# A change to a kernel

A Trainium2 kernel in Tile for eight cores. Each change is traced through the code before it is run; then its result is given, and at the end why.

## The inputs

From the reference program:

~~~python
D_MODEL = 1024
BATCH = 1
SEQ = 1024
DEPTH = 1
D_MIX = 2 * D_MODEL
D_SSM = D_MIX // 2
SSM_HEAD_DIM = 64
SSM_HEADS = D_SSM // SSM_HEAD_DIM
SSM_GROUPS = 2
SSM_HEADS_PER_GROUP = SSM_HEADS // SSM_GROUPS
D_STATE = 128
D_CONV = 5
CHUNK = 128
D_XBC = D_SSM + 2 * SSM_GROUPS * D_STATE
D_ATTN = D_MIX - D_SSM
ATTN_HEADS = 8
ATTN_HEAD_DIM = D_ATTN // ATTN_HEADS // 2
ATTN_V_DIM = 2 * ATTN_HEAD_DIM
Q_BLOCK = 128
D_IN_PROJ = D_SSM + D_XBC + 2 * SSM_HEADS + 4 * D_ATTN
ALPHA = (2.0 * DEPTH) ** 0.25
BETA = (8.0 * DEPTH) ** -0.25
LN_EPS = 1e-5
RMS_EPS = 1e-5
kernel_name = "hybrid_ssd_diffattn_deepnorm_encoder"
_first_inputs = setup_float32
_narrow_inputs = setup_float32
~~~

The reference program's inputs, by name, type and shape, before any split over the cores:

~~~text
x: bfloat16 [1, 1024, 1024]
ln_emb_g: bfloat16 [1024]
ln_emb_b: bfloat16 [1024]
w_in: bfloat16 [1, 1024, 6688]
conv_w: bfloat16 [1, 5, 1536]
conv_b: bfloat16 [1, 1536]
A_log_fwd: bfloat16 [1, 16]
A_log_bwd: bfloat16 [1, 16]
dt_bias_fwd: bfloat16 [1, 16]
dt_bias_bwd: bfloat16 [1, 16]
D_skip: bfloat16 [1, 16]
ssm_norm_g: bfloat16 [1, 1024]
lambda_q1: bfloat16 [1, 64]
lambda_k1: bfloat16 [1, 64]
lambda_q2: bfloat16 [1, 64]
lambda_k2: bfloat16 [1, 64]
subln_g: bfloat16 [1, 128]
w_out: bfloat16 [1, 2048, 1024]
ln_g: bfloat16 [1, 1024]
ln_b: bfloat16 [1, 1024]
~~~

## The kernel

This version passes the check below.

~~~python
import numpy as np
import ml_dtypes
import concourse.bass as bass
from concourse import mybir
from concourse.libnrt import PhysicalAddress, get_dma_mask_from_physical, logical_to_physical_core_id
AF = mybir.ActivationFunctionType
ALU = mybir.AluOpType
AX = mybir.AxisListType
BF = mybir.dt.bfloat16
F32 = mybir.dt.float32
ALLC = ("core_a", "core_b", "hbm")
GROUPS = [list(range(8))]
ALPHA = 2.0 ** 0.25
EPS = 1e-5
LAM_INIT = 0.8 - 0.6
GUARD = 3600.0
def input_shard_spec():
    return {
        "x": (None, ALLC, None),
        "A_log_fwd": (None, ALLC),
        "A_log_bwd": (None, ALLC),
        "dt_bias_fwd": (None, ALLC),
        "dt_bias_bwd": (None, ALLC),
        "D_skip": (None, ALLC),
    }
def _const_tables():
    pos = np.arange(1024)
    blk, off = pos // 128, pos % 128
    qrow = np.zeros((64, 1024), np.float32)
    for i in range(8):
        ind = (blk == i).astype(np.float32)
        qrow[i] = ind
        qrow[8 + i] = ind
        qrow[16 + i] = ind * off
    krow = np.zeros((8, 64, 1024), np.float32)
    dtile = np.zeros((8, 128, 128), np.float32)
    ar = np.arange(128)
    for h in range(8):
        slope = 2.0 ** -(h + 1)
        for i in range(8):
            s = np.sign(i - blk).astype(np.float32)
            krow[h, i] = -slope * s * 128 * (i - blk)
            krow[h, 8 + i] = slope * s * off
            krow[h, 16 + i] = -slope * s
        krow[h, 32:40] = 1.0
        dtile[h] = -slope * np.abs(ar[:, None] - ar[None, :])
    up = (ar[:, None] <= ar[None, :]).astype(np.float32)
    lo = (ar[:, None] >= ar[None, :]).astype(np.float32)
    misc = np.concatenate([np.eye(128, dtype=np.float32), up, lo, ((ar[:, None] % 32) == np.arange(8)[None, :]).astype(np.float32)], axis=1)
    b = ml_dtypes.bfloat16
    return qrow.astype(b), krow.astype(b), dtile.astype(b), misc.astype(b), np.concatenate([np.eye(128, dtype=np.float32), up, lo, np.ones((128, 128), np.float32)], axis=1)
def kernel(tc, ins, outs):
    nc = tc.nc
    out = outs[0]
    qrow_n, krow_n, dtile_n, misc_n, miscf_n = _const_tables()
    qrow_d = nc.inline_tensor(qrow_n, name="c_qrow")
    krow_d = nc.inline_tensor(krow_n, name="c_krow")
    dtile_d = nc.inline_tensor(dtile_n, name="c_dtile")
    misc_d = nc.inline_tensor(misc_n, name="c_misc")
    miscf_d = nc.inline_tensor(miscf_n, name="c_miscf")
    scr = nc.dram_tensor("scr_rows", [32, 128], F32)
    x, w_in, w_out = ins["x"], ins["w_in"], ins["w_out"]
    pid = nc.sync.partition_id()
    grp = pid // 4
    vpid = nc.vector.partition_id()
    import contextlib
    with contextlib.ExitStack() as st:
        pool = st.enter_context(tc.sbuf_pool(name="sb", bufs=1))
        wk = st.enter_context(tc.sbuf_pool(name="wk", bufs=2))
        pa = st.enter_context(tc.psum_pool(name="pa", bufs=2))
        pb = st.enter_context(tc.psum_pool(name="pb", bufs=4))
        st.enter_context(nc.allow_non_contiguous_dma(reason="column slices"))
        st.enter_context(nc.allow_low_precision(reason="bf16 kernel"))
        SHARE = {"res0": "xt", "xac": "pT1",  "xt": "xt", "E": "g8b", "sq2": "pT0", "us": "g2", "R0": "ga4", "R1": "ga5","R2":"ga6","R3":"ga7", "fin0": "pT1", "zt": "pT0", "fin1": "pT0", "hw": "g4a", "H0": "g4a", "H1": "wxs", "wbc": "g4b", "wqk": "g4c", "xe": "g4b", "usq": "g4c",
                 "bca": "g8", "rows": "g8", "dg": "g4d", "cbm": "g4d", "wtm": "g6", "yt": "g6", "cbr": "g4d", "xp": "g2", "u": "g2", "uT": "g2c", "xsT": "g2c", "yT": "g2c"}
        def T(name, shape, dt=BF):
            return pool.tile(shape, dt, name=name, tag=SHARE.get(name, name))
        def PA(dt=F32):
            return pa.tile([128, 1024], dt, name="psa", tag="A")
        def PB(shape, dt=F32):
            return pb.tile(shape, dt, name="psb", tag="B")
        ms = tc.manual_schedule()
        st.enter_context(ms)
        xt = T("xt", [128, 1024])
        nc.sync.dma_start(out=xt[:, 0:512], in_=x[0, :, 0:512])
        nc.scalar.dma_start(out=xt[:, 512:1024], in_=x[0, :, 512:1024])
        smr = T("smr", [64, 128])
        nc.scalar.dma_start(out=smr[0:8, :], in_=ins["ln_emb_g"][:].rearrange("(k p) -> k p", p=128))
        nc.scalar.dma_start(out=smr[8:16, :], in_=ins["ln_emb_b"][:].rearrange("(k p) -> k p", p=128))
        cmisc = T("cmisc", [128, 392])
        nc.scalar.dma_start(out=cmisc[:], in_=misc_d[:, :])
        ident, upm, lom = cmisc[:, 0:128], cmisc[:, 128:256], cmisc[:, 256:384]
        bmask = cmisc[:, 384:392]
        smc = T("smc", [32, 128])
        def wslice(col, n=128):
            return w_in[0, :, bass.ds(col, n)].rearrange("(k p) c -> p k c", p=128)
        wxs = T("wxs", [128, 8, 128])
        nc.sync.dma_start(out=wxs[:], in_=wslice(1024 + 128 * pid))
        wbc = T("wbc", [128, 8, 256])
        nc.sync.dma_start(out=wbc[:, :, 0:128], in_=wslice(2048 + 128 * grp))
        nc.sync.dma_start(out=wbc[:, :, 128:256], in_=wslice(2304 + 128 * grp))
        for j, col in enumerate((128 * pid, 1024 + 128 * grp, 1280 + 128 * grp)):
            nc.sync.dma_start(out=smc[5 * j:5 * j + 5, :], in_=ins["conv_w"][0, :, bass.ds(col, 128)])
            nc.sync.dma_start(out=smc[15 + j:16 + j, :], in_=ins["conv_b"][0:1, bass.ds(col, 128)])
        neghalf = T("neghalf", [128, 8], F32)
        nc.gpsimd.memset(neghalf[:], -0.5)
        zt = T("zt", [128, 512])
        nc.vector.memset(zt[:], 0.0)
        hTs = [T("hT%d" % q, [128, 10, 2, 128]) for q in range(4)]
        for q in range(4):
            nc.gpsimd.memset(hTs[q][:, 0, :, 126:128], 0.0)
            nc.gpsimd.memset(hTs[q][:, 9, :, 0:2], 0.0)
        va = T("va", [128, 8, 130])
        nc.gpsimd.memset(va[:, :, 128:130], 1.0)
        oq = T("oq", [128, 4])
        nc.gpsimd.memset(oq[:], 0.0)
        nc.gpsimd.memset(oq[:, 0:1], 1.0)
        nc.gpsimd.memset(oq[:, 3:4], 1.0)
        mx32 = T("mx32", [32, 32], F32)
        nc.gpsimd.memset(mx32[:], 0.0)
        xp = T("xp", [128, 1028])
        nc.gpsimd.memset(xp[:, 0:2], 0.0)
        nc.gpsimd.memset(xp[:, 1026:1028], 0.0)
        def rsqrt(dst, src, n, scale):
            tmp = wk.tile([128, n], F32, name="rs_t%d" % n)
            nc.vector.tensor_scalar(tmp[:], src, scale, EPS, op0=ALU.mult, op1=ALU.add)
            nc.gpsimd.tensor_tensor(dst, tmp[:], neghalf[:, 0:n], op=ALU.pow)
        st1 = T("st1", [128, 2, 6], F32)
        mv1 = T("mv1", [128, 2], F32)
        rs1 = T("rs1", [128, 1], F32)
        for i in range(2):
            nc.vector.bn_stats(st1[:, i, :], xt[:, i * 512:(i + 1) * 512])
        nc.vector.bn_aggr(mv1[:], st1[:].rearrange("p a b -> p (a b)"))
        rsqrt(rs1[:], mv1[:, 1:2], 1, 1.0)
        xn = T("xn", [128, 1024])
        hTr = [T("hTr%d" % q, [128, 2, 128]) for q in range(4)]
        pwm = PA()
        for i in range(10):
            nc.tensor.matmul(pwm[:, 0:512], lhsT=zt[:, 0:128], rhs=zt[:], start=True, stop=True)
        pgb = PA(BF)
        nc.tensor.transpose(pgb[:, 0:16], smr[0:16, :], ident[0:16, 0:16])
        gb = T("gb", [128, 16], F32)
        nc.scalar.copy(gb[:], pgb[:, 0:16])
        ptx = [PB([128, 256], BF) for q in range(4)]
        for s in range(2):
            nc.vector.tensor_scalar(xn[:, s * 512:(s + 1) * 512], xt[:, s * 512:(s + 1) * 512], mv1[:, 0:1], rs1[:], op0=ALU.subtract, op1=ALU.mult)
        for k in range(8):
            nc.tensor.transpose(ptx[k // 2][:, (k % 2) * 128:(k % 2) * 128 + 128], xn[:, k * 128:(k + 1) * 128], ident)
        for k in (0, 1, 4, 5):
            nc.vector.tensor_scalar(hTr[k // 2][:, k % 2, :], ptx[k // 2][:, (k % 2) * 128:(k % 2) * 128 + 128], gb[:, k:k + 1], gb[:, 8 + k:9 + k], op0=ALU.mult, op1=ALU.add)
        for k in (2, 3, 6, 7):
            nc.scalar.activation(hTr[k // 2][:, k % 2, :], ptx[k // 2][:, (k % 2) * 128:(k % 2) * 128 + 128], AF.Identity, bias=gb[:, 8 + k:9 + k], scale=gb[:, k:k + 1])
        nc.scalar.preload_act_table_set("silu_and_others")
        NCH = 4
        ch = [hTs[s][:, 1:9, :, :].rearrange("p r k t -> p r (k t)") for s in range(NCH)]
        with tc.collective(replica_groups=GROUPS, shared_outs=list(ch), sems=NCH) as cc:
            for s in range(NCH):
                n = cc.remote_dma_broadcast_einops(ch[s], hTr[s][:].rearrange("p k t -> p (k t)"), remote_sem=cc.sems[s], repeat="R p f -> S p R f")
                cc.wait_inc(cc.sems[s], n, acquire=[ch[s]])
        psm = PB([128, 64], BF)
        nc.tensor.transpose(psm[:, 0:18], smc[0:18, :], ident[0:18, 0:18])
        cwc = T("cwc", [128, 18], F32)
        nc.vector.tensor_copy(cwc[:], psm[:, 0:18])
        cwh = T("cwh", [128, 6], F32)
        nc.vector.tensor_scalar(cwh[:, 0:5], cwc[:, 0:5], 0.5, None, op0=ALU.mult)
        nc.vector.tensor_scalar(cwh[:, 5:6], cwc[:, 15:16], 0.5, None, op0=ALU.mult)
        wqk = T("wqk", [128, 8, 256])
        wtm = T("wtm", [128, 8, 384])
        wdt = T("wdt", [128, 8, 32])
        nc.gpsimd.tensor_copy(wdt[0:1, 0, 0:1], hTs[0][0:1, 1, 0, 0:1])
        dg = T("dg", [128, 3, 5, 128])
        for j in (1, 2):
            for k in range(5):
                nc.gpsimd.tensor_scalar(dg[:, j, k, :], ident, cwc[:, 5 * j + k:5 * j + k + 1], 1.0, op0=ALU.mult, op1=ALU.mult)
        nc.sync.dma_start(out=wdt[:], in_=w_in[0, :, 2560:2592].rearrange("(k p) c -> p k c", p=128))
        par = T("par", [128, 10])
        for j, n in enumerate(("A_log_fwd", "A_log_bwd", "dt_bias_fwd", "dt_bias_bwd", "D_skip")):
            nc.sync.dma_start(out=par[:, 2 * j:2 * j + 2], in_=ins[n][0:1, :].to_broadcast([128, 2]))
        nc.sync.dma_start(out=wqk[:, :, 0:128], in_=wslice(2592 + 128 * pid))
        cmf = T("cmf", [128, 512], F32)
        nc.sync.dma_start(out=cmf[:], in_=miscf_d[:, :])
        identf, upf, lof, onesf = (cmf[:, i * 128:(i + 1) * 128] for i in range(4))
        nc.sync.dma_start(out=wqk[:, :, 128:256], in_=wslice(3616 + 128 * pid))
        nc.sync.dma_start(out=wtm[:, :, 0:128], in_=wslice(5664 + 128 * pid))
        nc.sync.dma_start(out=wtm[:, :, 128:256], in_=wslice(0 + 128 * pid))
        nc.sync.dma_start(out=wtm[:, :, 256:384], in_=wslice(4640 + 128 * pid))
        qa = [T("qa0", [128, 1024]), T("qa1", [128, 1024])]
        ka = [T("ka0", [128, 1024]), T("ka1", [128, 1024])]
        nc.sync.dma_start(out=qa[0][64:128, :], in_=qrow_d[:, :])
        nc.sync.dma_start(out=qa[1][0:64, :], in_=qrow_d[:, :])
        kr = krow_d[bass.ds(pid, 1), :, :].rearrange("a p c -> (a p) c")
        nc.sync.dma_start(out=ka[0][64:128, :], in_=kr)
        nc.sync.dma_start(out=ka[1][0:64, :], in_=kr)
        dtile = T("dtile", [128, 128])
        nc.sync.dma_start(out=dtile[:], in_=dtile_d[bass.ds(pid, 1), :, :].rearrange("a p c -> (a p) c"))
        def hrhs(k, half):
            return hTs[k // 2][:, 1 + 4 * half:5 + 4 * half, k % 2, :]
        w4 = vpid % 4
        hw = T("hw", [128, 8, 260])
        wd4 = T("wd4", [128, 8, 4])
        psx = PA()
        psbc = [PB([128, 260]) for j in range(2)]
        psd = PB([128, 512])
        psdv = psd[:, 0:32].rearrange("p (t j) -> p t j", j=4)
        for s in range(4):
            ks = slice(2 * s, 2 * s + 2)
            for a in range(2):
                nc.vector.tensor_copy(hw[:, ks, 2 + a * 128:130 + a * 128], hTs[s][:, bass.ds(2 * w4 + 1 + a, 1), :, :].rearrange("p r k t -> p (r k) t"))
            nc.vector.tensor_copy(hw[:, ks, 0:2], hTs[s][:, bass.ds(2 * w4, 1), :, 126:128].rearrange("p r k t -> p (r k) t"))
            nc.vector.tensor_copy(hw[:, ks, 258:260], hTs[s][:, bass.ds(2 * w4 + 3, 1), :, 0:2].rearrange("p r k t -> p (r k) t"))
            for half in range(2):
                for k in range(2 * s, 2 * s + 2):
                    nc.tensor.matmul(psx[:, half * 512:(half + 1) * 512], lhsT=wxs[:, k, :], rhs=hrhs(k, half), start=(k == 0), stop=(k == 7))
            for j in range(2):
                for k in range(2 * s, 2 * s + 2):
                    nc.tensor.matmul(psbc[j][:], lhsT=wbc[:, k, j * 128:(j + 1) * 128], rhs=hw[:, k, :], start=(k == 0), stop=(k == 7))
        nc.vector.tensor_copy(wd4[:].rearrange("p k (d h) -> p k d h", d=2),
                              wdt[:].rearrange("p k (d h) -> p k d h", d=2)[:, :, :, bass.ds(2 * vpid, 2)])
        bcp = T("bcp", [128, 2, 260])
        for j in range(2):
            nc.vector.tensor_copy(bcp[:, j, :], psbc[j][:])
        nc.scalar.copy(xp[:, 2:514], psx[:, 0:512])
        nc.scalar.copy(xp[:, 514:1026], psx[:, 512:1024])
        for t in range(8):
            for k in range(8):
                nc.tensor.matmul(psdv[:, t, :], lhsT=hTs[k // 2][:, 1 + t, k % 2, :], rhs=wd4[:, k, :], start=(k == 0), stop=(k == 7))
        bco = T("bco", [128, 2, 256])
        bca = T("bca", [128, 8, 512])
        bcT = T("bcT", [128, 4, 2, 256])
        vgrp = vpid // 4
        def BT(c):
            return bcT[:, c // 2, 0, (c % 2) * 128:(c % 2) * 128 + 128]
        def CT(c):
            return bcT[:, c // 2, 1, (c % 2) * 128:(c % 2) * 128 + 128]
        xtm = T("xtm", [128, 8, 128])
        btm = T("btm", [128, 8, 128])
        xsT = T("xsT", [128, 1024])
        def bconv(j):
            ps = PB([128, 256])
            for k in range(5):
                nc.tensor.matmul(ps[:], lhsT=dg[:, 1 + j, k, :], rhs=bcp[:, j, k:k + 256], start=(k == 0), stop=(k == 4))
            nc.scalar.activation(bco[:, j, :], ps[:], AF.Silu, bias=cwc[:, 16 + j:17 + j])
        xac = T("xac", [128, 2, 1024], F32)
        def xconv(k):
            if k == 0:
                nc.vector.tensor_scalar(xac[:, 0, :], xp[:, 0:1024], cwh[:, 0:1], cwh[:, 5:6], op0=ALU.mult, op1=ALU.add)
            else:
                nc.vector.scalar_tensor_tensor(xac[:, 0, :], in0=xp[:, k:k + 1024], scalar=cwh[:, k:k + 1], in1=xac[:, 0, :], op0=ALU.mult, op1=ALU.add)
        def proj_half(ps, j, half, k0=0, k1=8):
            for k in range(k0, k1):
                nc.tensor.matmul(ps[:, half * 512:(half + 1) * 512], lhsT=wqk[:, k, j * 128:(j + 1) * 128], rhs=hrhs(k, half), start=(k == 0), stop=(k == 7))
        bconv(0)
        bconv(1)
        with tc.collective(replica_groups=GROUPS, shared_outs=[bca[:]], sems=1) as cc:
            (r,) = cc.sems
            n = cc.remote_dma_broadcast_einops(bca[:], bco[:].rearrange("p a b -> p (a b)"), remote_sem=r, repeat="R p f -> S p R f")
            cc.wait_inc(r, n, acquire=[bca[:]])
        dtx = T("dtx", [128, 4, 8], F32)
        nc.vector.tensor_tensor(dtx[:], psd[:, 0:32].rearrange("p (t j) -> p j t", j=4), par[:, 4:8].unsqueeze(2).to_broadcast([128, 4, 8]), op=ALU.add)
        dta_ = T("dtabs", [128, 32], F32)
        dtxf = dtx[:].rearrange("p a b -> p (a b)")
        nc.vector.scalar_tensor_tensor(dta_[:], in0=dtxf, scalar=-1.0, in1=dtxf, op0=ALU.mult, op1=ALU.max)
        nc.scalar.preload_act_table_set("natural_log_exp_and_others")
        aneg = T("aneg", [128, 4], F32)
        nc.scalar.activation(aneg[:], par[:, 0:4], AF.Exp)
        nc.scalar.activation(dta_[:], dta_[:], AF.Exp, scale=-1.0)
        nc.scalar.activation(dta_[:], dta_[:], AF.Ln, bias=1.0)
        xconv(0)
        xconv(1)
        xconv(2)
        nc.vector.tensor_scalar(aneg[:], aneg[:], -1.0, None, op0=ALU.mult)
        dt = T("dt", [128, 4, 8], F32)
        dtf = dt[:].rearrange("p a b -> p (a b)")
        nc.vector.scalar_tensor_tensor(dtf, in0=dtxf, scalar=0.0, in1=dta_[:], op0=ALU.max, op1=ALU.add)
        dtA = T("dtA", [128, 4, 8], F32)
        nc.vector.tensor_tensor(dtA[:], dt[:], aneg[:].unsqueeze(2).to_broadcast([128, 4, 8]), op=ALU.mult)
        dtAf = dtA[:].rearrange("p a b -> p (a b)")
        lnd = T("lnd", [128, 32], F32)
        nc.vector.tensor_scalar(lnd[:], dtf, 1e-30, None, op0=ALU.max)
        nc.scalar.activation(lnd[:], lnd[:], AF.Ln)
        psq = PA()
        proj_half(psq, 0, 0)
        proj_half(psq, 0, 1, 0, 2)
        ps = PB([128, 64])
        nc.tensor.matmul(ps[:, 0:16], lhsT=upf, rhs=dtAf[:, 0:16], start=True, stop=True)
        nc.tensor.matmul(ps[:, 16:32], lhsT=lof, rhs=dtAf[:, 16:32], start=True, stop=True)
        nc.tensor.matmul(ps[:, 32:64], lhsT=onesf, rhs=dtAf, start=True, stop=True)
        cs = T("cs", [128, 64], F32)
        nc.vector.tensor_copy(cs[:], ps[:])
        proj_half(psq, 0, 1, 2, 5)
        csT = PB([32, 128])
        nc.tensor.transpose(csT[:], cs[:, 0:32], identf)
        proj_half(psq, 0, 1, 5, 8)
        csr = T("csr", [32, 128], F32)
        nc.vector.tensor_copy(csr[:], csT[:])
        nc.sync.dma_start(out=scr[:, :], in_=csr[:])
        al = T("al", [128, 32], F32)
        nal = T("nal", [128, 32], F32)
        nc.vector.tensor_tensor(al[:], cs[:, 0:32], lnd[:], op=ALU.subtract)
        tmp32 = T("tmp32", [128, 32], F32)
        nc.vector.tensor_tensor(tmp32[:], cs[:, 32:64], al[:], op=ALU.subtract)
        ee = T("ee", [128, 96], F32)
        nc.scalar.activation(ee[:, 64:96], tmp32[:], AF.Exp)
        nc.scalar.activation(ee[:, 0:64], cs[:], AF.Exp)
        ee3 = ee[:].rearrange("p (a c) -> p a c", c=8)
        nc.scalar.preload_act_table_set("exp_and_others")
        nc.vector.tensor_scalar(nal[:], al[:], -1.0, None, op0=ALU.mult)
        xconv(3)
        xconv(4)
        sq2 = T("sq2", [128, 2, 1024])
        sqq, sqk = sq2[:, 0, :], sq2[:, 1, :]
        nc.scalar.mul(qa[0][0:64, :], psq[0:64, :], 0.125)
        nc.scalar.mul(qa[1][64:128, :], psq[64:128, :], 0.125)
        nc.scalar.activation(xac[:, 1, :], xac[:, 0, :], AF.Tanh)
        nc.scalar.activation(sqq, psq[:], AF.Square, scale=0.125)
        nc.vector.scalar_tensor_tensor(xsT[:], in0=xac[:, 1, :], scalar=1.0, in1=xac[:, 0, :], op0=ALU.add, op1=ALU.mult)
        psk = PA()
        proj_half(psk, 1, 0)
        proj_half(psk, 1, 1)
        R = [T("R%d" % j, [128, 8, 128], F32) for j in range(4)]
        scf = scr[:, :].rearrange("a b -> (a b)").unsqueeze(0)
        for j in range(4):
            nc.sync.dma_start(out=R[j][:].rearrange("p a b -> p (a b)"), in_=scf[:, j * 1024:(j + 1) * 1024].to_broadcast([128, 1024]))
        lqk = T("lqk", [128, 4, 64])
        for j, n in enumerate(("lambda_q1", "lambda_k1", "lambda_q2", "lambda_k2")):
            nc.sync.dma_start(out=lqk[:, j, :], in_=ins[n][0:1, :].to_broadcast([128, 64]))
        smg = T("smg", [16, 128])
        nc.sync.dma_start(out=smg[0:8, :], in_=ins["ssm_norm_g"][0, :].rearrange("(k p) -> k p", p=128))
        nc.sync.dma_start(out=smg[8:9, :], in_=ins["subln_g"][0:1, :])
        rows = T("rows", [128, 4, 1024])
        for j, n in enumerate(("ln_emb_g", "ln_emb_b")):
            nc.sync.dma_start(out=rows[:, j, :], in_=ins[n][:].unsqueeze(0).to_broadcast([128, 1024]))
        for j, n in enumerate(("ln_g", "ln_b")):
            nc.sync.dma_start(out=rows[:, 2 + j, :], in_=ins[n][0:1, :].to_broadcast([128, 1024]))
        wo = T("wo", [128, 16, 1024])
        for j in range(4):
            nc.sync.dma_start(out=wo[:, 4 * j:4 * j + 4, :], in_=w_out[0, 512 * j:512 * (j + 1), :].rearrange("(k p) c -> p k c", p=128))
        E = T("E", [128, 32, 128])
        mneg = T("mneg", [128, 2, 128], F32)
        for d, m in enumerate((upf, lof)):
            nc.gpsimd.tensor_scalar(mneg[:, d, :], m, 1e30, -1e30, op0=ALU.mult, op1=ALU.add)
        def RM(j4, eng):
            eng.tensor_tensor(R[j4][:], R[j4][:], mneg[:, j4 // 2, :].unsqueeze(1).to_broadcast([128, 8, 128]), op=ALU.add)
        def EE(j4):
            for jj in range(8 * j4, 8 * j4 + 8):
                nc.scalar.activation(E[:, jj, :], R[j4][:, jj % 8, :], AF.Exp, bias=nal[:, jj:jj + 1])
        xe = T("xe", [128, 8, 2, 128])
        x4 = xtm[:].rearrange("p c (h q) -> p c h q", h=2)
        xD = T("xD", [128, 8, 128])
        nc.scalar.activation(sqk, psk[:], AF.Square)
        nc.scalar.copy(ka[1][64:128, :], psk[64:128, :])
        nc.vector.tensor_copy(ka[0][0:64, :], psk[0:64, :])
        def EM(j4):
            nc.vector.tensor_tensor(E[:, 8 * j4:8 * j4 + 8, :], E[:, 8 * j4:8 * j4 + 8, :], cbr[:], op=ALU.mult)
        H = [T("H%d" % d, [128, 8, 128]) for d in range(2)]
        nc.gpsimd.memset(H[0][:, 0, :], 0.0)
        nc.gpsimd.memset(H[1][:, 7, :], 0.0)
        stps = [T("ss%d" % q, [128, 2, 256]) for q in range(4)]
        def ST(q):
            ps = PB([128, 2, 256])
            for c in range(2):
                nc.tensor.matmul(ps[:, c, :], lhsT=btm[:, 2 * q + c, :], rhs=xe[:, 2 * q + c, :, :].rearrange("p d f -> p (d f)"), start=True, stop=True)
            nc.scalar.copy(stps[q][:], ps[:])
        def HREC(k, d):
            src = (k - 1) if d == 0 else (8 - k)
            dst = k if d == 0 else (7 - k)
            eng = nc.vector
            for h in range(2):
                eng.scalar_tensor_tensor(
                    H[d][:, dst, h * 64:(h + 1) * 64], in0=H[d][:, src, h * 64:(h + 1) * 64],
                    scalar=ee3[:, 4 + 2 * d + h, src:src + 1],
                    in1=stps[src // 2][:, src % 2, d * 128 + h * 64:d * 128 + (h + 1) * 64], op0=ALU.mult, op1=ALU.add)
        gz = T("gz", [128, 8, 256])
        nlam = T("nlam", [128, 1], F32)
        fl = T("fl", [1, 1], mybir.dt.int32)
        mt = T("mt", [32, 32], F32)
        pst_ = {}
        th_ = [T("th%d" % i, [128, 256], F32) for i in range(2)]
        def TM(t):
            ps = PB([128, 384])
            for k in range(8):
                nc.tensor.matmul(ps[:], lhsT=hTs[k // 2][:, 1 + t, k % 2, :], rhs=wtm[:, k, :], start=(k == 0), stop=(k == 7))
            pst_[t] = ps
        def TME(t):
            ps = pst_[t]
            th = th_[t % 2]
            nc.scalar.activation(th[:], ps[:, 0:256], AF.Tanh, scale=0.5)
            nc.scalar.copy(va[:, t, 0:128], ps[:, 256:384])
            nc.vector.scalar_tensor_tensor(gz[:, t, :], in0=th[:], scalar=1.0, in1=ps[:, 0:256], op0=ALU.add, op1=ALU.mult)
        TM(0)
        psn = PB([128, 16])
        for t in range(8):
            nc.tensor.matmul(psn[:, t:t + 1], lhsT=sqq[:, t * 128:(t + 1) * 128], rhs=va[:, 0, 128:129], start=True, stop=True)
        for t in range(8):
            nc.tensor.matmul(psn[:, 8 + t:9 + t], lhsT=sqk[:, t * 128:(t + 1) * 128], rhs=va[:, 0, 128:129], start=True, stop=True)
        mx2 = T("mx2", [128, 2], F32)
        nc.vector.tensor_reduce(mx2[:], psn[:].rearrange("p (a t) -> p a t", a=2), axis=AX.X, op=ALU.max)
        ps = PB([128, 1024], BF)
        for c in range(8):
            nc.tensor.transpose(ps[:, c * 128:(c + 1) * 128], xsT[:, c * 128:(c + 1) * 128], ident)
        nc.vector.tensor_copy(xtm[:].rearrange("p c f -> p (c f)"), ps[:])
        for d in range(2):
            for h in range(2):
                s2 = ee3[:, 8 + 2 * d + h, :].unsqueeze(2).to_broadcast([128, 8, 64])
                nc.gpsimd.tensor_tensor(xe[:, :, d, h * 64:(h + 1) * 64], x4[:, :, h, :], s2, op=ALU.mult)
        nc.vector.tensor_copy(bcT[:].rearrange("p w a t -> p w (a t)"), bca[:, bass.ds(4 * vgrp, 4), :])
        RM(0, nc.vector)
        TME(0)
        TM(1)
        psm2 = PB([2, 128])
        nc.tensor.transpose(psm2[:], mx2[:], identf)
        nc.vector.tensor_reduce(mx32[0:2, 0:1], psm2[:], axis=AX.X, op=ALU.max)
        nc.vector.transpose(mt[:], mx32[:])
        nc.vector.tensor_scalar(fl[:], mt[0:1, 0:1], mt[0:1, 1:2], GUARD, op0=ALU.mult, op1=ALU.is_gt)
        TME(1)
        RM(1, nc.vector)
        EE(0)
        ps = PB([128, 1024], BF)
        for c in range(8):
            nc.tensor.transpose(ps[:, c * 128:(c + 1) * 128], BT(c), ident)
        nc.vector.tensor_copy(btm[:].rearrange("p c f -> p (c f)"), ps[:])
        cbr = T("cbr", [128, 8, 128])
        for q in range(2):
            ps = PB([128, 4, 128])
            for c in range(4):
                nc.tensor.matmul(ps[:, c, :], lhsT=BT(4 * q + c), rhs=CT(4 * q + c), start=True, stop=True)
            nc.scalar.copy(cbr[:, 4 * q:4 * q + 4, :], ps[:])
        TM(2)
        TME(2)
        rv = nc.values_load(fl[0:1, 0:1], engines=[mybir.EngineType.PE, mybir.EngineType.DVE], min_val=0, max_val=1, skip_runtime_bounds_check_because="flag is 0 or 1")
        mxc = T("mxc", [128, 128], F32)
        mrow = T("mrow", [128, 128])
        with tc.If(rv > 0):
            nc.vector.memset(mxc[:], 0.0)
            for r_, base in ((0, 96), (1, 32)):
                for i in range(8):
                    ps = PA()
                    for half in range(2):
                        nc.tensor.matmul(ps[:, half * 512:(half + 1) * 512], lhsT=qa[r_][:, i * 128:(i + 1) * 128], rhs=ka[r_][:, half * 512:(half + 1) * 512], start=True, stop=True)
                    nc.tensor.matmul(ps[:, i * 128:(i + 1) * 128], lhsT=ident, rhs=dtile[:], start=False, stop=True, skip_group_check=True)
                    nc.vector.tensor_reduce(mxc[:, base + i:base + i + 1], ps[:], axis=AX.X, op=ALU.max)
            ps = PB([128, 128])
            nc.tensor.transpose(ps[:], mxc[:], identf)
            nc.vector.tensor_scalar(mrow[:], ps[:], -1.0, None, op0=ALU.mult)
            for r_, base in ((0, 96), (1, 32)):
                nc.vector.tensor_tensor(qa[r_][base:base + 8, :].rearrange("p (b t) -> p b t", b=8),
                                        mrow[base:base + 8, :].unsqueeze(1).to_broadcast([8, 8, 128]),
                                        bmask[base:base + 8, :].unsqueeze(2).to_broadcast([8, 8, 128]), op=ALU.mult)
        pT = [T("pT%d" % h_, [128, 8, 2, 512]) for h_ in range(2)]
        def S(half, J):
            ps = PA()
            for r_ in range(2):
                o_ = ps[:, r_ * 512:(r_ + 1) * 512]
                nc.tensor.matmul(o_, lhsT=ka[r_][:, J * 128:(J + 1) * 128], rhs=qa[r_][:, half * 512:(half + 1) * 512], start=True, stop=True)
                if J // 4 == half:
                    jj = J % 4
                    nc.tensor.matmul(ps[:, r_ * 512 + jj * 128:r_ * 512 + (jj + 1) * 128], lhsT=ident, rhs=dtile[:], start=False, stop=True, skip_group_check=True)
            nc.scalar.activation(pT[half][:, J, :, :].rearrange("p a b -> p (a b)"), ps[:], AF.Exp)
        o_all = T("o_all", [128, 8, 128])
        ssq = T("ssq", [128, 8], F32)
        rs_o = T("rs_o", [128, 8], F32)
        ya = T("ya", [128, 8, 128])
        av_ = {}
        def AVM(i, r_):
            half, ii = i // 4, i % 4
            if r_ == 0:
                av_[i] = PB([128, 2, 256])
            ps = av_[i]
            for J in range(8):
                nc.tensor.matmul(ps[:, r_, 0:129], lhsT=pT[half][:, J, r_, ii * 128:(ii + 1) * 128], rhs=va[:, J, 0:129], start=(J == 0), stop=(J == 7))
        def AV(i):
            AVM(i, 0)
            AVM(i, 1)
            AVE(i)
        def AVE(i):
            ps = av_[i]
            rr = wk.tile([128, 2], F32, name="rr")
            nc.vector.reciprocal(rr[:], ps[:, :, 128])
            t1 = wk.tile([128, 128], F32, name="t1")
            if True:
                nc.vector.tensor_scalar(t1[:], ps[:, 1, 0:128], rr[:, 1:2], nlam[:], op0=ALU.mult, op1=ALU.mult)
            nc.vector.scalar_tensor_tensor(o_all[:, i, :], in0=ps[:, 0, 0:128], scalar=rr[:, 0:1], in1=t1[:], op0=ALU.mult, op1=ALU.add)
            sq = wk.tile([128, 128], BF, name="sq")
            nc.scalar.activation(sq[:], o_all[:, i, :], AF.Square, accum_out=ssq[:, i:i + 1])
        epsc = T("epsc", [128, 1], F32)
        nc.gpsimd.memset(epsc[:], EPS)
        def arsqrt(dst, src, scale):
            nc.scalar.activation(dst, src, AF.Ln, bias=epsc[:], scale=scale)
            nc.scalar.activation(dst, dst, AF.Exp, scale=-0.5)
        def YA(i0, i1):
            for i in range(i0, i1):
                nc.vector.scalar_tensor_tensor(ya[:, i, :], in0=o_all[:, i, :], scalar=rs_o[:, i:i + 1], in1=gz[:, i, 0:128], op0=ALU.mult, op1=ALU.mult)
        def YAP0(i0, i1):
            nc.gpsimd.tensor_tensor(ya[:, i0:i1, :], o_all[:, i0:i1, :], gz[:, i0:i1, 0:128], op=ALU.mult)
        def YAP1(i0, i1):
            for i in range(i0, i1):
                nc.gpsimd.tensor_scalar(ya[:, i, :], ya[:, i, :], rs_o[:, i:i + 1], 1.0, op0=ALU.mult, op1=ALU.mult)
        yt = T("yt", [128, 8, 2, 128])
        def YOFF(q):
            ps = PB([128, 2, 4, 64])
            for c in range(2):
                cc_ = 2 * q + c
                for d in range(2):
                    nc.tensor.matmul(ps[:, c, 2 * d:2 * d + 2, :].rearrange("p a b -> p (a b)"), lhsT=CT(cc_), rhs=H[d][:, cc_, :], start=True, stop=True)
            for c in range(2):
                cc_ = 2 * q + c
                nc.vector.tensor_tensor(yt[:, cc_, :, :].rearrange("p d (h f) -> p (d h) f", h=2), ps[:, c, :, :],
                                        ee3[:, 0:4, cc_].unsqueeze(2).to_broadcast([128, 4, 64]), op=ALU.mult)
        u = T("u", [128, 8, 128])
        def YD(q):
            ps = PB([128, 4, 128])
            sl = slice(4 * q, 4 * q + 4)
            nc.tensor.matmul(ps[:].rearrange("p c f -> p (c f)"), lhsT=ident, rhs=xD[:, sl, :].rearrange("p c f -> p (c f)"), start=True, stop=False, skip_group_check=True)
            for c in range(4):
                cc_ = 4 * q + c
                for d in range(2):
                    for h in range(2):
                        nc.tensor.matmul(ps[:, c, h * 64:(h + 1) * 64], lhsT=E[:, (2 * d + h) * 8 + cc_, :], rhs=xtm[:, cc_, h * 64:(h + 1) * 64], start=False, stop=False, skip_group_check=True)
            for d in range(2):
                nc.tensor.matmul(ps[:], lhsT=ident, rhs=yt[:, sl, d, :], start=False, stop=(d == 1), skip_group_check=True)
            nc.vector.tensor_tensor(u[:, sl, :], ps[:], gz[:, sl, 128:256], op=ALU.mult)
        hres = T("hres", [128, 1024], F32)
        usq = T("usq", [128, 8, 128])
        us = T("us", [128, 8, 128])
        S(0, 0)
        ST(0)
        ST(3)
        for h in range(2):
            nc.gpsimd.tensor_tensor(xD[:, :, h * 64:(h + 1) * 64], x4[:, :, h, :], par[:, 8 + h:9 + h].unsqueeze(2).to_broadcast([128, 8, 64]), op=ALU.mult)
        RM(2, nc.gpsimd)
        RM(3, nc.gpsimd)
        TM(3)
        TME(3)
        HREC(1, 0)
        HREC(1, 1)
        S(0, 1)
        ST(1)
        ST(2)
        EE(1)
        TM(4)
        TME(4)
        HREC(2, 0)
        HREC(2, 1)
        HREC(3, 0)
        HREC(3, 1)
        EM(0)
        S(0, 2)
        TM(5)
        TME(5)
        HREC(4, 0)
        HREC(4, 1)
        HREC(5, 0)
        HREC(5, 1)
        S(0, 3)
        EE(2)
        EM(1)
        TM(6)
        TME(6)
        HREC(6, 0)
        HREC(6, 1)
        HREC(7, 0)
        HREC(7, 1)
        S(0, 4)
        TM(7)
        TME(7)
        EE(3)
        EM(2)
        lm = T("lm", [128, 2, 64], F32)
        nc.vector.tensor_tensor(lm[:], lqk[:, 0:4:2, :], lqk[:, 1:4:2, :], op=ALU.mult)
        lsum = T("lsum", [128, 2], F32)
        nc.vector.tensor_reduce(lsum[:], lm[:], axis=AX.X, op=ALU.add)
        nc.scalar.activation(lsum[:], lsum[:], AF.Exp)
        nc.vector.tensor_tensor(nlam[:], lsum[:, 1:2], lsum[:, 0:1], op=ALU.subtract)
        nc.vector.tensor_scalar(nlam[:], nlam[:], -LAM_INIT, None, op0=ALU.add)
        psg = PB([128, 16], BF)
        nc.tensor.transpose(psg[:, 0:9], smg[0:9, :], ident[0:9, 0:9])
        gsf = T("gsf", [128, 9], F32)
        nc.vector.tensor_scalar(gsf[:, 0:8], psg[:, 0:8], 0.5, None, op0=ALU.mult)
        nc.vector.tensor_scalar(gsf[:, 8:9], psg[:, 8:9], 0.5 * (1.0 - LAM_INIT), None, op0=ALU.mult)
        S(0, 5)
        YOFF(0)
        YOFF(1)
        S(0, 6)
        YOFF(2)
        EM(3)
        S(0, 7)
        nc.scalar.preload_act_table_set("natural_log_exp_and_others")
        YOFF(3)
        nc.gpsimd.tensor_tensor(hres[:], xn[:], rows[:, 0, :], op=ALU.mult)
        nc.gpsimd.tensor_tensor(hres[:], hres[:], rows[:, 1, :], op=ALU.add)
        nc.gpsimd.tensor_scalar(hres[:], hres[:], ALPHA, 1.0, op0=ALU.mult, op1=ALU.mult)
        uT = T("uT", [128, 8, 128])
        uR = T("uR", [128, 8, 128])
        for J in range(8):
            S(1, J)
            AVM(J // 2, J % 2)
            if J == 0:
                YD(0)
            if J % 2:
                AVE(J // 2)
            if J == 1:
                YD(1)
            if J == 2:
                pst = PB([128, 1024], BF)
                for c in range(8):
                    nc.tensor.transpose(pst[:, c * 128:(c + 1) * 128], u[:, c, :], ident)
                nc.vector.tensor_copy(uT[:].rearrange("p c f -> p (c f)"), pst[:])
                with tc.collective(replica_groups=GROUPS, shared_outs=[uR[:]], sems=1) as cc:
                    (r,) = cc.sems
                    n = cc.remote_dma_broadcast_einops(uR[:], uT[:], remote_sem=r, rearrange="R p S f -> S p R f")
                    cc.wait_inc(r, n, acquire=[uR[:]])
            if J % 4 == 3:
                i = J // 2
                arsqrt(rs_o[:, i - 1:i + 1], ssq[:, i - 1:i + 1], 1.0 / 128)
                YAP0(i - 1, i + 1)
                YAP1(i - 1, i + 1)
            if J == 4:
                nc.gpsimd.tensor_tensor(usq[:], uR[:], uR[:], op=ALU.mult)
                for j in range(8):
                    nc.gpsimd.tensor_scalar(us[:, j, :], uR[:, j, :], gsf[:, j:j + 1], 1.0, op0=ALU.mult, op1=ALU.mult)
        psr = PB([128, 2])
        for g in range(2):
            for j in range(4):
                nc.tensor.matmul(psr[:, g:g + 1], lhsT=usq[:, 4 * g + j, :], rhs=va[:, 0, 128:129], start=(j == 0), stop=(j == 3))
        rs_u = T("rs_u", [128, 2], F32)
        arsqrt(rs_u[:], psr[:], 1.0 / 2048)
        psy = [PB([128, 512], BF) for q in range(2)]
        yT = T("yT", [128, 8, 128])
        for i in range(4, 8):
            AVM(i, 0)
            AVM(i, 1)
            AVE(i)
            if i == 5:
                arsqrt(rs_o[:, 4:6], ssq[:, 4:6], 1.0 / 128)
                YAP0(4, 6)
                YAP1(4, 6)
        arsqrt(rs_o[:, 6:8], ssq[:, 6:8], 1.0 / 128)
        for c in range(4):
            nc.tensor.transpose(psy[0][:, c * 128:(c + 1) * 128], ya[:, c, :], ident)
        YA(6, 8)
        nc.vector.tensor_scalar(yT[:, 0:4, :].rearrange("p c f -> p (c f)"), psy[0][:], gsf[:, 8:9], None, op0=ALU.mult)
        def SSMOUT(g):
            ps = PA()
            for hf in range(2):
                for j in range(4):
                    nc.tensor.matmul(ps[:, hf * 512:(hf + 1) * 512], lhsT=us[:, 4 * g + j, :], rhs=wo[:, 4 * g + j, hf * 512:(hf + 1) * 512], start=(j == 0), stop=(j == 3))
            return ps
        pg0 = SSMOUT(0)
        for c in range(4, 8):
            nc.tensor.transpose(psy[1][:, (c - 4) * 128:(c - 3) * 128], ya[:, c, :], ident)
        nc.vector.tensor_scalar(yT[:, 4:8, :].rearrange("p c f -> p (c f)"), psy[1][:], gsf[:, 8:9], None, op0=ALU.mult)
        yR = T("yR", [128, 8, 128])
        with tc.collective(replica_groups=GROUPS, shared_outs=[yR[:]], sems=1) as cc:
            (r,) = cc.sems
            n = cc.remote_dma_broadcast_einops(yR[:], yT[:], remote_sem=r, rearrange="R p S f -> S p R f")
            cc.wait_inc(r, n, acquire=[yR[:]])
        pg1 = SSMOUT(1)
        for g, ps in ((0, pg0), (1, pg1)):
            nc.vector.scalar_tensor_tensor(hres[:], in0=ps[:], scalar=rs_u[:, g:g + 1], in1=hres[:], op0=ALU.mult, op1=ALU.add)
        ps = PA()
        st2 = T("st2", [128, 2, 6], F32)
        for hf in range(2):
            for j in range(8):
                nc.tensor.matmul(ps[:, hf * 512:(hf + 1) * 512], lhsT=yR[:, j, :], rhs=wo[:, 8 + j, hf * 512:(hf + 1) * 512], start=(j == 0), stop=(j == 7))
            nc.vector.tensor_tensor(hres[:, hf * 512:(hf + 1) * 512], ps[:, hf * 512:(hf + 1) * 512], hres[:, hf * 512:(hf + 1) * 512], op=ALU.add)
            nc.vector.bn_stats(st2[:, hf, :], hres[:, hf * 512:(hf + 1) * 512])
        mv2 = T("mv2", [128, 2], F32)
        rs2 = T("rs2", [128, 1], F32)
        nc.vector.bn_aggr(mv2[:], st2[:].rearrange("p a b -> p (a b)"))
        arsqrt(rs2[:], mv2[:, 1:2], 1.0)
        res = [T("res%d" % h, [128, 512]) for h in range(2)]
        fin = [T("fin%d" % h, [128, 8, 512]) for h in range(2)]
        nb = T("nb", [128, 1], F32)
        g2, b2 = rows[:, 2, :], rows[:, 3, :]
        nc.vector.scalar_tensor_tensor(hres[:, 0:512], in0=hres[:, 0:512], scalar=mv2[:, 0:1], in1=g2[:, 0:512], op0=ALU.subtract, op1=ALU.mult)
        nc.vector.scalar_tensor_tensor(nb[:], in0=mv2[:, 0:1], scalar=-1.0, in1=rs2[:], op0=ALU.mult, op1=ALU.mult)
        nc.scalar.activation(res[1][:], hres[:, 512:1024], AF.Identity, bias=nb[:], scale=rs2[:])
        nc.vector.scalar_tensor_tensor(res[0][:], in0=hres[:, 0:512], scalar=rs2[:], in1=b2[:, 0:512], op0=ALU.mult, op1=ALU.add)
        nc.vector.tensor_tensor(res[1][:], res[1][:], g2[:, 512:1024], op=ALU.mult)
        nc.vector.tensor_tensor(res[1][:], res[1][:], b2[:, 512:1024], op=ALU.add)
        with tc.collective(replica_groups=GROUPS, shared_outs=[fin[0][:], fin[1][:]], sems=2) as cc:
            for arm in tc.SwitchCoreId([mybir.EngineType.Pool], n=128):
                rank = arm.logical % 8
                dst = logical_to_physical_core_id(arm.logical - rank, arm.node_id_4, trn_type="TRN2")
                pad = PhysicalAddress.from_phys(dst, node_id=arm.node_id_4)
                mask = get_dma_mask_from_physical(int(arm) % 128, dst)
                for h in range(2):
                    cc.remote_dma(fin[h][:, rank, :], res[h][:], remote_sem=cc.sems[h], pid=pad.pnc, routing_id=pad.rid, dma_engine_mask=mask)
                if rank == 0:
                    for h in range(2):
                        tot = 0
                        for r in range(8):
                            src = logical_to_physical_core_id(arm.logical + r, arm.node_id_4, trn_type="TRN2")
                            tot += get_dma_mask_from_physical(src, dst).bit_count()
                        cc.wait_inc(cc.sems[h], tot, acquire=[fin[h][:]])
        orr = out[0, :, :].rearrange("(t p) d -> p t d", p=128)
        with tc.If(pid == 0):
            for h in range(2):
                for t in range(2):
                    nc.sync.dma_start(out=orr[:, 4 * t:4 * t + 4, 512 * h:512 * (h + 1)], in_=fin[h][:, 4 * t:4 * t + 4, :])
~~~

## The check

Each version is built for the chip and then run in the instruction-level simulator with its race detector on. The run must end, and the outputs must be finite and agree with the reference within bounds. A version can fail by a data race, a semaphore race, a deadlock, NaN or inf, wrong values, a read of memory that it has not written, or a refusal by the build. The simulator fills memory that was never written with NaN and refuses most reads of bytes that still belong to an earlier tile. Tile gives a tile its slot at its first write; tiles of one tag take their slots in the order in which the code first writes them, while other ready work may be reordered; a deadlock over slots is found when the kernel is built.

## Change 1, to the kernel above

~~~diff
--- before.py
+++ after.py
@@ -71,7 +71,7 @@
         pb = st.enter_context(tc.psum_pool(name="pb", bufs=4))
         st.enter_context(nc.allow_non_contiguous_dma(reason="column slices"))
         st.enter_context(nc.allow_low_precision(reason="bf16 kernel"))
-        SHARE = {"res0": "xt", "xac": "pT1",  "xt": "xt", "E": "g8b", "sq2": "pT0", "us": "g2", "R0": "ga4", "R1": "ga5","R2":"ga6","R3":"ga7", "fin0": "pT1", "zt": "pT0", "fin1": "pT0", "hw": "g4a", "H0": "g4a", "H1": "wxs", "wbc": "g4b", "wqk": "g4c", "xe": "g4b", "usq": "g4c",
+        SHARE = {"res0": "xt", "xac": "pT0", "M": "wo",  "xt": "xt", "E": "g8b", "sq2": "pT1", "us": "g2", "R0": "ga4", "R1": "ga5","R2":"ga6","R3":"ga7", "fin0": "pT1", "zt": "pT0", "fin1": "pT0", "hw": "g4a", "H0": "g4a", "H1": "wxs", "wbc": "g4b", "wqk": "g4c", "xe": "g4b", "usq": "g4c",
                  "bca": "g8", "rows": "g8", "dg": "g4d", "cbm": "g4d", "wtm": "g6", "yt": "g6", "cbr": "g4d", "xp": "g2", "u": "g2", "uT": "g2c", "xsT": "g2c", "yT": "g2c"}
         def T(name, shape, dt=BF):
             return pool.tile(shape, dt, name=name, tag=SHARE.get(name, name))
@@ -146,6 +146,8 @@
             nc.vector.tensor_scalar(xn[:, s * 512:(s + 1) * 512], xt[:, s * 512:(s + 1) * 512], mv1[:, 0:1], rs1[:], op0=ALU.subtract, op1=ALU.mult)
         for k in range(8):
             nc.tensor.transpose(ptx[k // 2][:, (k % 2) * 128:(k % 2) * 128 + 128], xn[:, k * 128:(k + 1) * 128], ident)
+        for i in range(14):
+            nc.tensor.matmul(pwm[:, 0:512], lhsT=zt[:, 0:128], rhs=zt[:], start=True, stop=True)
         for k in (0, 1, 4, 5):
             nc.vector.tensor_scalar(hTr[k // 2][:, k % 2, :], ptx[k // 2][:, (k % 2) * 128:(k % 2) * 128 + 128], gb[:, k:k + 1], gb[:, 8 + k:9 + k], op0=ALU.mult, op1=ALU.add)
         for k in (2, 3, 6, 7):
@@ -313,6 +315,7 @@
         nc.scalar.mul(qa[1][64:128, :], psq[64:128, :], 0.125)
         nc.scalar.activation(xac[:, 1, :], xac[:, 0, :], AF.Tanh)
         nc.scalar.activation(sqq, psq[:], AF.Square, scale=0.125)
+        nc.vector.tensor_copy(bcT[:].rearrange("p w a t -> p w (a t)"), bca[:, bass.ds(4 * vgrp, 4), :])
         nc.vector.scalar_tensor_tensor(xsT[:], in0=xac[:, 1, :], scalar=1.0, in1=xac[:, 0, :], op0=ALU.add, op1=ALU.mult)
         psk = PA()
         proj_half(psk, 1, 0)
@@ -332,24 +335,24 @@
             nc.sync.dma_start(out=rows[:, j, :], in_=ins[n][:].unsqueeze(0).to_broadcast([128, 1024]))
         for j, n in enumerate(("ln_g", "ln_b")):
             nc.sync.dma_start(out=rows[:, 2 + j, :], in_=ins[n][0:1, :].to_broadcast([128, 1024]))
-        wo = T("wo", [128, 16, 1024])
-        for j in range(4):
-            nc.sync.dma_start(out=wo[:, 4 * j:4 * j + 4, :], in_=w_out[0, 512 * j:512 * (j + 1), :].rearrange("(k p) c -> p k c", p=128))
         E = T("E", [128, 32, 128])
         mneg = T("mneg", [128, 2, 128], F32)
         for d, m in enumerate((upf, lof)):
             nc.gpsimd.tensor_scalar(mneg[:, d, :], m, 1e30, -1e30, op0=ALU.mult, op1=ALU.add)
-        def RM(j4, eng):
-            eng.tensor_tensor(R[j4][:], R[j4][:], mneg[:, j4 // 2, :].unsqueeze(1).to_broadcast([128, 8, 128]), op=ALU.add)
+        M = T("M", [128, 4, 8, 128], F32)
+        for j4 in range(4):
+            nc.gpsimd.tensor_tensor(M[:, j4], mneg[:, j4 // 2, :].unsqueeze(1).to_broadcast([128, 8, 128]),
+                                    nal[:, 8 * j4:8 * j4 + 8].unsqueeze(2).to_broadcast([128, 8, 128]), op=ALU.add)
+        def RM(j4):
+            nc.vector.tensor_tensor(R[j4][:], R[j4][:], M[:, j4], op=ALU.add)
         def EE(j4):
-            for jj in range(8 * j4, 8 * j4 + 8):
-                nc.scalar.activation(E[:, jj, :], R[j4][:, jj % 8, :], AF.Exp, bias=nal[:, jj:jj + 1])
+            nc.scalar.activation(E[:, 8 * j4:8 * j4 + 8, :], R[j4][:], AF.Exp)
         xe = T("xe", [128, 8, 2, 128])
         x4 = xtm[:].rearrange("p c (h q) -> p c h q", h=2)
         xD = T("xD", [128, 8, 128])
         nc.scalar.activation(sqk, psk[:], AF.Square)
         nc.scalar.copy(ka[1][64:128, :], psk[64:128, :])
-        nc.vector.tensor_copy(ka[0][0:64, :], psk[0:64, :])
+        nc.scalar.copy(ka[0][0:64, :], psk[0:64, :])
         def EM(j4):
             nc.vector.tensor_tensor(E[:, 8 * j4:8 * j4 + 8, :], E[:, 8 * j4:8 * j4 + 8, :], cbr[:], op=ALU.mult)
         H = [T("H%d" % d, [128, 8, 128]) for d in range(2)]
@@ -386,6 +389,9 @@
             th = th_[t % 2]
             nc.scalar.activation(th[:], ps[:, 0:256], AF.Tanh, scale=0.5)
             nc.scalar.copy(va[:, t, 0:128], ps[:, 256:384])
+        def TMG(t):
+            ps = pst_[t]
+            th = th_[t % 2]
             nc.vector.scalar_tensor_tensor(gz[:, t, :], in0=th[:], scalar=1.0, in1=ps[:, 0:256], op0=ALU.add, op1=ALU.mult)
         TM(0)
         psn = PB([128, 16])
@@ -403,9 +409,9 @@
             for h in range(2):
                 s2 = ee3[:, 8 + 2 * d + h, :].unsqueeze(2).to_broadcast([128, 8, 64])
                 nc.gpsimd.tensor_tensor(xe[:, :, d, h * 64:(h + 1) * 64], x4[:, :, h, :], s2, op=ALU.mult)
-        nc.vector.tensor_copy(bcT[:].rearrange("p w a t -> p w (a t)"), bca[:, bass.ds(4 * vgrp, 4), :])
-        RM(0, nc.vector)
+        RM(0)
         TME(0)
+        TMG(0)
         TM(1)
         psm2 = PB([2, 128])
         nc.tensor.transpose(psm2[:], mx2[:], identf)
@@ -413,18 +419,17 @@
         nc.vector.transpose(mt[:], mx32[:])
         nc.vector.tensor_scalar(fl[:], mt[0:1, 0:1], mt[0:1, 1:2], GUARD, op0=ALU.mult, op1=ALU.is_gt)
         TME(1)
-        RM(1, nc.vector)
-        EE(0)
-        ps = PB([128, 1024], BF)
+        TMG(1)
+        psbt = PB([128, 1024], BF)
         for c in range(8):
-            nc.tensor.transpose(ps[:, c * 128:(c + 1) * 128], BT(c), ident)
-        nc.vector.tensor_copy(btm[:].rearrange("p c f -> p (c f)"), ps[:])
+            nc.tensor.transpose(psbt[:, c * 128:(c + 1) * 128], BT(c), ident)
         cbr = T("cbr", [128, 8, 128])
         for q in range(2):
             ps = PB([128, 4, 128])
             for c in range(4):
                 nc.tensor.matmul(ps[:, c, :], lhsT=BT(4 * q + c), rhs=CT(4 * q + c), start=True, stop=True)
             nc.scalar.copy(cbr[:, 4 * q:4 * q + 4, :], ps[:])
+        EE(0)
         TM(2)
         TME(2)
         rv = nc.values_load(fl[0:1, 0:1], engines=[mybir.EngineType.PE, mybir.EngineType.DVE], min_val=0, max_val=1, skip_runtime_bounds_check_because="flag is 0 or 1")
@@ -446,6 +451,9 @@
                 nc.vector.tensor_tensor(qa[r_][base:base + 8, :].rearrange("p (b t) -> p b t", b=8),
                                         mrow[base:base + 8, :].unsqueeze(1).to_broadcast([8, 8, 128]),
                                         bmask[base:base + 8, :].unsqueeze(2).to_broadcast([8, 8, 128]), op=ALU.mult)
+        nc.vector.tensor_copy(btm[:].rearrange("p c f -> p (c f)"), psbt[:])
+        RM(1)
+        TMG(2)
         pT = [T("pT%d" % h_, [128, 8, 2, 512]) for h_ in range(2)]
         def S(half, J):
             ps = PA()
@@ -522,49 +530,56 @@
         hres = T("hres", [128, 1024], F32)
         usq = T("usq", [128, 8, 128])
         us = T("us", [128, 8, 128])
+        for h in range(2):
+            nc.gpsimd.tensor_tensor(xD[:, :, h * 64:(h + 1) * 64], x4[:, :, h, :], par[:, 8 + h:9 + h].unsqueeze(2).to_broadcast([128, 8, 64]), op=ALU.mult)
         S(0, 0)
+        TM(3)
+        TME(3)
+        TMG(3)
+        S(0, 1)
         ST(0)
         ST(3)
-        for h in range(2):
-            nc.gpsimd.tensor_tensor(xD[:, :, h * 64:(h + 1) * 64], x4[:, :, h, :], par[:, 8 + h:9 + h].unsqueeze(2).to_broadcast([128, 8, 64]), op=ALU.mult)
-        RM(2, nc.gpsimd)
-        RM(3, nc.gpsimd)
-        TM(3)
-        TME(3)
-        HREC(1, 0)
-        HREC(1, 1)
-        S(0, 1)
+        RM(2)
+        TM(4)
+        TME(4)
+        TMG(4)
         ST(1)
         ST(2)
         EE(1)
-        TM(4)
-        TME(4)
+        HREC(1, 0)
+        HREC(1, 1)
+        S(0, 2)
+        EM(0)
         HREC(2, 0)
         HREC(2, 1)
+        TM(5)
+        TME(5)
+        TMG(5)
+        EE(2)
         HREC(3, 0)
         HREC(3, 1)
-        EM(0)
-        S(0, 2)
-        TM(5)
-        TME(5)
+        RM(3)
+        wo = T("wo", [128, 16, 1024])
+        for j in range(4):
+            nc.sync.dma_start(out=wo[:, 4 * j:4 * j + 4, :], in_=w_out[0, 512 * j:512 * (j + 1), :].rearrange("(k p) c -> p k c", p=128))
         HREC(4, 0)
         HREC(4, 1)
+        S(0, 3)
+        TM(6)
+        TME(6)
+        TMG(6)
         HREC(5, 0)
         HREC(5, 1)
-        S(0, 3)
-        EE(2)
-        EM(1)
-        TM(6)
-        TME(6)
+        S(0, 4)
+        EE(3)
         HREC(6, 0)
         HREC(6, 1)
+        TM(7)
+        TME(7)
+        TMG(7)
         HREC(7, 0)
         HREC(7, 1)
-        S(0, 4)
-        TM(7)
-        TME(7)
-        EE(3)
-        EM(2)
+        EM(1)
         lm = T("lm", [128, 2, 64], F32)
         nc.vector.tensor_tensor(lm[:], lqk[:, 0:4:2, :], lqk[:, 1:4:2, :], op=ALU.mult)
         lsum = T("lsum", [128, 2], F32)
@@ -580,12 +595,13 @@
         S(0, 5)
         YOFF(0)
         YOFF(1)
+        EM(2)
         S(0, 6)
         YOFF(2)
-        EM(3)
+        YOFF(3)
         S(0, 7)
         nc.scalar.preload_act_table_set("natural_log_exp_and_others")
-        YOFF(3)
+        EM(3)
         nc.gpsimd.tensor_tensor(hres[:], xn[:], rows[:, 0, :], op=ALU.mult)
         nc.gpsimd.tensor_tensor(hres[:], hres[:], rows[:, 1, :], op=ALU.add)
         nc.gpsimd.tensor_scalar(hres[:], hres[:], ALPHA, 1.0, op0=ALU.mult, op1=ALU.mult)
~~~

### Trace

1. The diff, hunk by hunk.
   - `SHARE`: `xac` moves to tag `pT0`, `sq2` to `pT1`, and a new `M` goes on `wo`.
   - Fourteen more matmuls write `pwm[:, 0:512]` from `zt`.
   - The `bcT` copy moves ahead of the `xsT` write.
   - The `wo` tile and its DMAs move after `RM(3)`. `M` is built on Pool. `RM` adds `M` on Vector. `EE` becomes one activation without bias. The `ka[0]` copy goes to Scalar.
   - `TME` is split into `TME` and `TMG`.
   - The `btm` transposes keep a PSUM tile `psbt` whose copy comes after the `If`; `EE(0)` moves behind the `cbr` copies.
   - The `S`, `ST`, `TM`, `HREC`, `RM`, `EE`, `EM` and `YOFF` calls are reordered, and `xD` goes first.

2. Tags `pT0` and `pT1`. By first write, `pT0` now holds `zt`, `xac`, `pT[0]`, `fin[1]`, and `pT1` holds `sq2`, `pT[1]`, `fin[0]`. Sizes per partition are: `xac` 2·1024·4 = 8192 B, `sq2` 4096 B, `pT` 8·2·512·2 = 16384 B, so neither slot grows. Does `xac` land on a live `zt`? The last `zt` reads are the fourteen added matmuls, which precede `xconv(0)` in the code and need only `zt`. Does `pT[0]` at `S(0, 0)` land on a live `xac`? Its last reader is the `xsT` `scalar_tensor_tensor`, far earlier. `sq2` is last read by the sixteen `psn` matmuls, and `pT[1]` is first written by `S(1, 0)`. Both chains run forward in time.

3. Added matmuls. `pwm` and `pgb` are the two `A` slots, and the next `PA()` is `psx`. Each added matmul is `start=True` and nothing reads `pwm`. The concurrent readers take `ptx` and `pgb`, which are other tiles in other banks. The extended life of `pwm` ends on PE before `psx` on the same queue, so no wait points backwards.

4. `M` on `wo`. `M` is 4·8·128·4 = 16384 B and `wo` is 16·1024·2 = 32768 B, so the slot keeps its size. `M` is first written by Pool right after `mneg`. `wo` is first written by the sync DMAs placed after `RM(3)`, the last `M` reader. While the DMA waits for `RM(3)`, what stands behind it on sync? Only the final output stores, so nothing `RM(3)` needs is blocked. `wo` is read first in `SSMOUT`, under the same name and after these DMAs.

5. Values of `M`. Pool adds `mneg[:, j4 // 2]` broadcast over 8 chunks to `nal[:, 8*j4:8*j4+8]` broadcast over 128 columns; both are SBUF fp32. For j4 = 0, column jj of the group takes `nal[:, jj]`, the bias that the removed `bias=nal[:, jj:jj + 1]` gave; j4 = 3 takes 24 to 31. Where the mask is 1, `mneg` is 1e30 − 1e30 = 0 and M is `nal`. Elsewhere it is about −1e30, whose exponential is 0. `nal` is written by Vector before the Pool code. R + M is finite, and no bias is applied twice. The output slice `E[:, 8*j4:8*j4+8, :]` matches `R[j4][:]` at [128, 8, 128].

6. The `bcT` move. It still follows the collective's `wait_inc` with `acquire=[bca[:]]`. Could Vector stall on peers that need this Vector? The broadcast needs `bco`, which comes from PE, Scalar, `bcp` and Pool's `dg`; every Vector write among them is earlier in the code on every core. The `rows` tile shares tag `g8` with `bca`, and its DMA now has the last `bca` reader before it in the code.

7. `ka[0]` on Scalar. Scalar may read PSUM and write SBUF, and partitions 0 to 63 hold on both sides. The other half, rows 64 to 127, comes from the DMA. `psk` is then read by Scalar alone.

8. `psbt` and the `B` slots, four buffers. First writes run: TM(0), `psn`, the `xsT` transposes, TM(1), `psm2`, `psbt`, `cbr` q=0, `cbr` q=1, TM(2), then `PB([128, 128])` inside the `If`. Does that tenth tile wait for `psbt`, whose copy `nc.vector.tensor_copy(btm[:]...psbt[:])` stands after the `If`? At that point the live ones are `psbt` and TM(2), since `TMG(2)` also stands after the `If`. The two `cbr` tiles were drained by Scalar before it. Slots come from a pool of free ones, so two remain. A strict rotation of slots would put the tenth tile on `psbt`'s slot (sixth plus four) and close a cycle; the free-pool allocation leaves no such cycle. This is the riskiest place.

9. The split `TME`. `th_` has two tiles. `TME(2)` overwrites `th_[0]` after `TMG(0)`; `TME(4)` comes after `TMG(2)`, and `TME(3)` after `TMG(1)`. `TMG` is called for 0, 1, 2, 3, 4, 5, 6 and 7, so all of `gz` is written before `YD`. Scalar's `va` copy and Vector's `gz` read touch one bank, and the dependence tracker serializes pairs of engines on a bank. The Trainium skill's PSUM page says even two reads collide there, so that serialization matters; both are tracked accesses of one tile.

10. The reordered recurrences. `HREC(1, 0)` reads `stps[0]`, and `HREC(1, 1)` has src 7 and reads `stps[3]`; ST(0) and ST(3) precede. `HREC(3)` reads src 2 and src 5, which are `stps[1]` and `stps[2]`, after ST(1) and ST(2). `HREC(7)` reads src 6 and src 1. `btm` is copied after the `If` and before ST(0). All `HREC` calls precede `YOFF(0)`.

11. Exponentials. EE(1) follows RM(1), EE(2) follows RM(2), and EE(3) follows RM(3). EM(0) follows EE(0) and `cbr`; EM(1), EM(2) and EM(3) follow their EE. EM(3) and YOFF(3) precede `YD(0)`. `yt` takes tag `g6` after TM(7) has read `wtm`. EE(3) precedes the natural-log preload on Scalar.

12. Cycles between queues. Vector's RM(0) waits for Pool's M. Pool before M waits for `upf`, `lof` and `nal` only. Pool's `xe` waits for Vector's `xtm`, which is ahead of RM(0). PE's TM(4) needs a slot freed by Vector's TMG(3) or by Scalar's ST copies, both earlier. Every wait points at an earlier line.

13. Weighing. Tag lifetimes, values and coverage of `gz` and `E` all hold. The riskiest new access is the `If`'s `PB` tile while `psbt` and TM(2) stay live; the drained `cbr` tiles close it. The forecast is that the version passes, with a slot deadlock as the remaining doubt.

Verdict before the run: it passes the check (chance of passing: 84 in 100).

### Result

The version passed the check.

## Why change 1 passed

A near version deadlocked:

~~~text
concourse.bass_interp.DeadlockException: Deadlock detected!
Tile psb_641 (needed by I-642, InstMatmult from kernel.py::432) is waiting for a slot of tag 'B' of pool 'pb' (bufs=4); all of that tag's slots are held by psb_569, psb_615, psb_624, psb_631.
Tile M_545 (needed by I-546, InstTensorTensor from kernel.py::347) is waiting for a slot of tag 'wo' of pool 'sb' (bufs=1); all of that tag's slots are held by wo_536.
If the tiles on a line above must be live at the same time, raise bufs= for their tag or give some of them another tag.
[cut]
~~~

From that version to this one:

~~~diff
--- before.py
+++ after.py
@@ -336,7 +336,4 @@
         for j, n in enumerate(("ln_g", "ln_b")):
             nc.sync.dma_start(out=rows[:, 2 + j, :], in_=ins[n][0:1, :].to_broadcast([128, 1024]))
-        wo = T("wo", [128, 16, 1024])
-        for j in range(4):
-            nc.sync.dma_start(out=wo[:, 4 * j:4 * j + 4, :], in_=w_out[0, 512 * j:512 * (j + 1), :].rearrange("(k p) c -> p k c", p=128))
         E = T("E", [128, 32, 128])
         mneg = T("mneg", [128, 2, 128], F32)
@@ -423,4 +420,5 @@
         nc.vector.tensor_scalar(fl[:], mt[0:1, 0:1], mt[0:1, 1:2], GUARD, op0=ALU.mult, op1=ALU.is_gt)
         TME(1)
+        TMG(1)
         psbt = PB([128, 1024], BF)
         for c in range(8):
@@ -455,5 +453,4 @@
                                         bmask[base:base + 8, :].unsqueeze(2).to_broadcast([8, 8, 128]), op=ALU.mult)
         nc.vector.tensor_copy(btm[:].rearrange("p c f -> p (c f)"), psbt[:])
-        TMG(1)
         RM(1)
         TMG(2)
@@ -563,4 +560,7 @@
         HREC(3, 1)
         RM(3)
+        wo = T("wo", [128, 16, 1024])
+        for j in range(4):
+            nc.sync.dma_start(out=wo[:, 4 * j:4 * j + 4, :], in_=w_out[0, 512 * j:512 * (j + 1), :].rearrange("(k p) c -> p k c", p=128))
         HREC(4, 0)
         HREC(4, 1)
~~~

The likeliest break was the slot that `M` and `wo` now share: `"M": "wo"` in a pool with `bufs=1`. The version holds because `wo = T("wo", ...)` and its DMAs stand after `RM(3)`, the last reader of `M`. `M` is therefore written first and released before `wo` is first written.

The near version wrote `wo` first. Its readers include the `SSMOUT` matmuls, whose `us` depends on `M` through `E` and `u`, so `wo` cannot be released before `M` is written. The message names the wait: `M_545` waits for tag `wo`, held by `wo_536`.

Its `B` line is likely a consequence. Counting ids from `wo_536`, the holders are TM(0), TM(1), `psm2` and `psbt`, and `psb_641` is the first `cbr` tile. Vector stands at `RM(0)`, which needs `M`. `TMG(0)`, the `psm2` reduce, `TMG(1)` and the `btm` copy are queued behind it, so none of the four is freed.

The rule comes from the check's text and the message: a slot is taken at first write, tiles of one tag in code order. With `M` granted, at most three `B` tiles would stay live at the `If` even with the late `TMG(1)`, so that move looks unnecessary for this deadlock (not run). In the kernel before the change `wo` had its tag alone.

On a chip. No chip run of this version is shown, and a pass in the simulator leaves that open.

The trace in hindsight. Step 4 decided it: `M` is written first, and "`wo` is first written by the sync DMAs placed after `RM(3)`".

Step 12 is false in "Pool before M waits for `upf`, `lof` and `nal` only": earlier Pool lines also wait, the `wdt` `tensor_copy` for `hTs[0]` and the `dg` products for `cwc`. Those inputs come from earlier lines, so no cycle follows. Its claim that TM(4) "needs a slot freed by Vector's TMG(3) or by Scalar's ST copies" is also false: after the `If` only TM(3), ST(0) and ST(3) take `B` tiles before it, so a fourth slot comes free without them, through the `btm` copy, `TMG(2)` or the read inside the `If`, all earlier lines too.

Step 13 put the main risk at the `If`'s `PB` tile. The near run stopped earlier, at the first `cbr` tile, with `M` waiting for `wo`. Step 8's count of ten `B` tiles, with two live at the `If`, agrees with the code. The pass settles its slot doubt for this build.

To carry over. When a change puts a new temporary on the single-buffer tag of a long-lived tile, check that the temporary's first write and last read both precede that tile's first write in the code, or that the temporary's first write follows that tile's last read. When a build reports several slot waits, trace which one starves the others.
